# A change to a kernel

A Trainium2 kernel in Tile for eight cores. Each change is traced through the code before it is run; then its result is given, and at the end why.

## The inputs

From the reference program:

~~~python
D_MODEL = 1024
BATCH = 1
SEQ = 1024
DEPTH = 1
ATTN_WIDTH = D_MODEL // 2
ATTN_HEAD_DIM = 64
ATTN_QK_DIM = ATTN_HEAD_DIM // 2
ATTN_HEADS = ATTN_WIDTH // ATTN_HEAD_DIM
POOL_WIDTH = D_MODEL // 4
POOL_WINDOWS = (2, 4, 8, 16)
POOL_GROUPS = len(POOL_WINDOWS)
POOL_GROUP_DIM = POOL_WIDTH // POOL_GROUPS
CONV_WIDTH = D_MODEL // 4
CONV_GROUPS = 4
CONV_K = 3
MIX_WIDTH = ATTN_WIDTH + POOL_WIDTH + CONV_WIDTH
IN_WIDTH = 3 * ATTN_WIDTH + POOL_WIDTH + 3 * CONV_WIDTH
D_FF = ((8 * D_MODEL // 3 + 255) // 256) * 256
Q_BLOCK = 128
EPS = 1e-6
kernel_name = "hymba_style_diffattn_pool_shortconv_encoder"
_drawn_inputs = setup_float32
def setup_float32(seed: int = 0) -> dict:
    key = jax.random.key(0)
    ks = jax.random.split(key, 20)
    f32 = jnp.float32
    n = lambda k, shape, s: jax.random.normal(k, shape, f32) * s
    return {
        "x": n(ks[0], (BATCH, SEQ, D_MODEL), 1.0),
        "c": n(ks[1], (BATCH, D_MODEL), 1.0),
        "w_ada": n(ks[2], (DEPTH, D_MODEL, 6 * D_MODEL), D_MODEL ** -0.5),
        "b_ada": n(ks[3], (DEPTH, 6 * D_MODEL), 0.02),
        "g_mix": 1.0 + n(ks[4], (DEPTH, D_MODEL), 0.1),
        "w_in": n(ks[5], (DEPTH, D_MODEL, IN_WIDTH), D_MODEL ** -0.5),
        "lambda_q1": n(ks[6], (DEPTH, ATTN_QK_DIM), 0.1),
        "lambda_k1": n(ks[7], (DEPTH, ATTN_QK_DIM), 0.1),
        "lambda_q2": n(ks[8], (DEPTH, ATTN_QK_DIM), 0.1),
        "lambda_k2": n(ks[9], (DEPTH, ATTN_QK_DIM), 0.1),
        "g_subln": 1.0 + n(ks[10], (DEPTH, ATTN_WIDTH), 0.1),
        "w_pool": n(ks[11], (DEPTH, POOL_GROUPS, POOL_GROUP_DIM, POOL_GROUP_DIM), POOL_GROUP_DIM ** -0.5),
        "pool_scale": 1.0 + n(ks[12], (DEPTH, POOL_WIDTH), 0.1),
        "conv_w": n(ks[13], (DEPTH, CONV_K, CONV_WIDTH), 0.5),
        "w_out": n(ks[14], (DEPTH, MIX_WIDTH, D_MODEL), MIX_WIDTH ** -0.5),
        "g_ffn": 1.0 + n(ks[15], (DEPTH, D_MODEL), 0.1),
        "w_gate_up": n(ks[16], (DEPTH, D_MODEL, 2 * D_FF), D_MODEL ** -0.5),
        "w_down": n(ks[17], (DEPTH, D_FF, D_MODEL), D_FF ** -0.5),
        "g_final": 1.0 + n(ks[18], (D_MODEL,), 0.1),
    }
def setup_float32(seed=0):
    import zlib
    import numpy as np
    out = dict(_drawn_inputs(seed))
    spreads = {}
    factors = {'lambda_q1': 8.0, 'lambda_k1': 8.0, 'lambda_q2': 6.15, 'lambda_k2': 8.0}
    for name, (base, spread) in spreads.items():
        noise = np.random.default_rng([zlib.crc32(name.encode()), seed]).standard_normal(out[name].shape)
        drawn = base * np.exp(spread * noise) if base else spread * noise
        out[name] = __import__('jax').numpy.asarray(drawn.astype(out[name].dtype))
    for name, factor in factors.items():
        out[name] = (out[name] * factor).astype(out[name].dtype)
    return out
def setup_inputs():
    return {k: jnp.asarray(v).astype(jnp.bfloat16) for k, v in setup_float32(0).items()}
~~~

## The kernel

This version passes the check below.

~~~python
import contextlib
import numpy as np
import ml_dtypes
from concourse import bass, mybir
from concourse.libnrt import PhysicalAddress, logical_to_physical_core_id
from concourse.replica_groups import get_dma_mask_from_physical
BF = mybir.dt.bfloat16
F32 = mybir.dt.float32
AF = mybir.ActivationFunctionType
ALU = mybir.AluOpType
AX = mybir.AxisListType
ds = bass.ds
EPS = 1e-6
LAMBDA_INIT = 0.2
QSCALE = 32 ** -0.5
GROUPS = [list(range(8))]
A8 = ("core_a", "core_b", "hbm")
def input_shard_spec():
    return {
        "x": (None, A8, None),
        "c": (None, A8),
        "w_ada": (None, A8, None),
        "g_subln": (None, A8),
    }
def _tables():
    bf = ml_dtypes.bfloat16
    pos = np.arange(1024)
    blk, r = (pos // 128) * 128.0, (pos % 128) * 1.0
    one = np.ones(1024)
    aug = np.zeros((8, 5, 4, 1024))
    ct = np.zeros((8, 128, 128))
    edge = np.zeros((8, 128, 258))
    for h in range(8):
        s = 2.0 ** (-(h + 1))
        aug[h, :, 0] = [0 * one, -s * blk, -s * r, one, one]
        aug[h, :, 1] = [one, one, one, s * blk, s * r]
        aug[h, :, 2] = [one, -one, -one, -s * blk, -s * r]
        aug[h, :, 3] = aug[h, :, 0]
        k = np.arange(128)[:, None]
        q = np.arange(128)[None, :]
        ct[h] = -2.0 * s * np.maximum(0, k - q)
        edge[h, :, 0] = float(h > 0)
        edge[h, :, 1] = float(h < 7)
        t = h * 128 + np.arange(128)
        for g, w in enumerate((2, 4, 8, 16)):
            lo = np.clip(t - w // 2, 0, 1024)
            hi = np.clip(t + w - w // 2, 0, 1024)
            b = 64 * (g % 2)
            edge[h, b:b + 64, 2 + 128 * (g // 2):130 + 128 * (g // 2)] = 1.0 / (hi - lo)
    return dict(
        aug=aug.astype(bf), ct=ct.astype(bf),
        ident=np.eye(128).astype(bf), edge=edge.astype(np.float32),
    )
def kernel(tc, ins, outs):
    with contextlib.ExitStack() as es:
        _body(tc, ins, outs, es)
def _body(tc, ins, outs, es):
    nc = tc.nc
    T = {k: nc.inline_tensor(v, name="tab_" + k) for k, v in _tables().items()}
    x, w_in, w_ada = ins["x"][0], ins["w_in"][0], ins["w_ada"][0]
    w_out, w_gu, w_dn = ins["w_out"][0], ins["w_gate_up"][0], ins["w_down"][0]
    out = outs[0][0]
    PE, ACT, DVE, POOL, SP = nc.tensor, nc.scalar, nc.vector, nc.gpsimd, nc.sync
    SYNC = mybir.DependencyInfo(mybir.DependencyClass.Sync, mybir.DependencyReason.DATA)
    per = es.enter_context(tc.sbuf_pool(name="per", bufs=1))
    wk = es.enter_context(tc.sbuf_pool(name="wk", bufs=2))
    wts = es.enter_context(tc.sbuf_pool(name="wts", bufs=1))
    early = contextlib.ExitStack()
    ea = early.enter_context(tc.sbuf_pool(name="ea", bufs=1))
    mid = es.enter_context(tc.sbuf_pool(name="mid", bufs=1, side="right"))
    wpo = es.enter_context(tc.sbuf_pool(name="wpo", bufs=1, side="right"))
    attn = contextlib.ExitStack()
    at_ = attn.enter_context(tc.sbuf_pool(name="at_", bufs=1, side="right"))
    es.enter_context(tc.manual_schedule())
    ACT.preload_act_table_set("natural_log_exp_and_others")
    wz = per.tile([128, 512], BF, name="wz")
    DVE.memset(wz[:], 0.0)
    xo = per.tile([128, 1024], BF, name="xo")
    SP.dma_start(out=xo[:], in_=x)
    crow = per.tile([1, 128], BF, name="crow")
    SP.dma_start(out=crow[:], in_=ins["c"][:, :])
    ident = per.tile([128, 128], BF, name="ident")
    SP.dma_start(out=ident[:], in_=T["ident"][:, :])
    wa = ea.tile([128, 48, 128], BF, name="wa")
    adav = w_ada.rearrange("p (m c) -> p m c", c=128)
    SP.dma_start(out=wa[:, 0:16, :], in_=adav[:, 0:16, :])
    pid = SP.partition_id()
    pid_g = POOL.partition_id()
    G = ea.tile([128, 2, 10, 512], BF, name="G")
    Gv = G[:].rearrange("p a r (j c) -> p a r j c", c=128)
    for a in range(2):
        POOL.memset(Gv[:, a, 0, :, 120:128], 0.0)
        POOL.memset(Gv[:, a, 9, :, 0:8], 0.0)
    sm = per.tile([72, 128], BF, name="sm")
    for (o, n, src) in ((0, 48, ins["b_ada"][0]), (48, 8, ins["g_mix"][0]), (56, 8, ins["g_ffn"][0]),
                        (64, 6, ins["conv_w"][0].rearrange("k c -> (k c)")), (70, 2, ins["pool_scale"][0])):
        POOL.dma_start(out=sm[o:o + n, :], in_=src.rearrange("(a p) -> a p", p=128))
    wbd = mid.tile([128, 2, 128], BF, name="wbd")
    POOL.memset(wbd[:], 0.0)
    QK = at_.tile([128, 3, 1024], BF, name="QK")
    DVE.memset(QK[:].rearrange("p a b -> p (a b)").bitcast(F32), 0.0)
    nmt = [at_.tile([128, 128], BF, name=f"nm{b}") for b in range(2)]
    for b in range(2):
        DVE.memset(nmt[b][:], 0.0)
    KR = [slice(64 * p, 64 * p + 64) for p in range(2)]
    wr = ea.tile([128, 8, 192], BF, name="wr")
    for s in range(3):
        SP.dma_start(out=wr[:, :, s * 64:(s + 1) * 64],
                     in_=w_in[:, ds(pid * 64 + s * 512, 64)].rearrange("(j p) c -> p j c", p=128))
    for p in range(2):
        SP.dma_start(out=QK[64 * p + 32:64 * p + 37, :], in_=T["aug"][ds(pid, 1), :, 0:3, :].rearrange("o a b c -> (o a) b c"))
    CT = at_.tile([128, 128], BF, name="CT")
    SP.dma_start(out=CT[:], in_=T["ct"][ds(pid, 1)].rearrange("o a c -> (o a) c"))
    lv = per.tile([128, 4, 32], BF, name="lv")
    for i, nm in enumerate(("lambda_q1", "lambda_k1", "lambda_q2", "lambda_k2")):
        SP.dma_start(out=lv[:, i, :], in_=ins[nm][0].partition_broadcast(128))
    gb = per.tile([128, 64], BF, name="gb")
    SP.dma_start(out=gb[:], in_=ins["g_subln"][0].partition_broadcast(128))
    edge = mid.tile([128, 258], F32, name="edge")
    SP.dma_start(out=edge[:], in_=T["edge"][ds(pid, 1)].rearrange("o a b -> (o a) b"))
    for g in range(4):
        b = 64 * (g % 2)
        SP.dma_start(out=wbd[b:b + 64, g // 2, b:b + 64], in_=ins["w_pool"][0, g])
    bulk, issued = [], []
    wpc = wpo.tile([128, 8, 1024], BF, name="wpc", offset=0)
    wo = wpo.tile([128, 8, 1024], BF, name="wo", offset=16384)
    NT = [(i * 512, 512) for i in range(5)] + [(2560, 256)]
    NF = len(NT)
    gsrc = w_gu.rearrange("(j p) c -> p j c", p=128)
    wg, wd = {}, {}
    def q_wpc(o):
        bulk.append(lambda: SP.dma_start(out=wpc[:, :, o:o + 256], in_=w_in[:, 1536 + o:1792 + o].rearrange("(j p) c -> p j c", p=128)))
    q_wpc(0)
    for h in range(2):
        bulk.append(lambda h=h: SP.dma_start(out=wa[:, 16 + 16 * h:32 + 16 * h, :], in_=adav[:, 16 + 16 * h:32 + 16 * h, :]))
    for o in (256, 512, 768):
        q_wpc(o)
    for h in range(4):
        bulk.append(lambda h=h: SP.dma_start(out=wo[:, 2 * h:2 * h + 2, :], in_=w_out[256 * h:256 * h + 256, :].rearrange("(j p) c -> p j c", p=128)))
    def q_gu(pool, i):
        def go(b, h):
            o, n = NT[i]
            if i not in wg:
                wg[i] = pool().tile([128, 2, 8, n], BF, name=f"wg{i}")
            return SP.dma_start(out=wg[i][:, b, 4 * h:4 * h + 4], in_=gsrc[:, 4 * h:4 * h + 4, 2816 * b + o:2816 * b + o + n])
        for b in range(2):
            for h in range(2):
                bulk.append(lambda b=b, h=h: go(b, h))
    def q_dn(i):
        def go(h):
            o, n = NT[i]
            nj = n // 128
            if i not in wd:
                wd[i] = (pools["late1"].tile([128, nj, 1024], BF, name=f"wd{i}") if i < 4 else
                         wpo.tile([128, nj, 1024], BF, name=f"wd{i}", offset=20480 + 8192 * (i - 4)))
            s = slice(h * nj // 2, (h + 1) * nj // 2)
            return SP.dma_start(out=wd[i][:, s], in_=w_dn[o + s.start * 128:o + s.stop * 128, :].rearrange("(j p) c -> p j c", p=128))
        for h in range(2):
            bulk.append(lambda h=h: go(h))
    pools = {}
    for i in range(NF):
        q_gu((lambda: wts) if i < 4 else (lambda: pools["late2"]) if i == 4 else (lambda: pools["late1"]), i)
        if i > 0:
            q_dn(i - 1)
    q_dn(NF - 1)
    gfb = per.tile([128, 1024], BF, name="gfb")
    bulk.append(lambda: SP.dma_start(out=gfb[:], in_=ins["g_final"][:].partition_broadcast(128)))
    def pump(n, after=None):
        for _ in range(min(n, len(bulk))):
            d = bulk.pop(0)()
            if len(issued) >= 3:
                tc.add_manual_dep(d.ins, issued[-3].ins.name, SYNC, reason="pace")
            if after is not None:
                tc.add_manual_dep(d.ins, after.ins.name, SYNC, reason="gate")
                after = None
            issued.append(d)
    eps = per.tile([128, 1], F32, name="eps")
    DVE.memset(eps[:], EPS)
    one11 = per.tile([1, 1], BF, name="one11")
    DVE.memset(one11[:], 1.0)
    vaug = at_.tile([128, 8, 2, 65], BF, name="vaug")
    DVE.memset(vaug[:, :, :, 64:65], 1.0)
    def rsqrt(dst, ss, n, tag, bias=eps):
        ln = wk.tile([128, dst.shape[1]], F32, name="ln", tag="ln" + tag)
        ACT.activation(out=ln[:], in_=ss, func=AF.Ln, bias=bias[:], scale=1.0 / n)
        return ACT.activation(out=dst, in_=ln[:], func=AF.Exp, scale=-0.5)
    xoT = per.tile([128, 8, 128], BF, name="xoT")
    madA = ea.tile([128, 8, 16], F32, name="madA")
    madB = per.tile([128, 8, 32], F32, name="madB")
    mpA = per.tile([128, 16], F32, name="mpA")
    mpB = per.tile([128, 32], F32, name="mpB")
    smT = per.tile([128, 72], F32, name="smT")
    modsA = per.tile([128, 16], F32, name="modsA")
    modsB = per.tile([128, 32], F32, name="modsB")
    A1 = per.tile([128, 8], F32, name="A1")
    A2 = per.tile([128, 8], F32, name="A2")
    sh1b = per.tile([128, 8], BF, name="sh1b")
    ps = es.enter_context(tc.psum_pool(name="ps", bufs=1))
    BK = 2048
    pst = ps.tile([128, 512], F32, name="pst", offset=0)
    tp = [ps.tile([128, 4, 128], BF, name=f"tp{a}", offset=(1 + a) * BK) for a in range(2)]
    smp = ps.tile([128, 72], BF, name="smp", offset=3 * BK)
    pq = [ps.tile([128, 512], F32, name=f"pq{h}", offset=(4 + h) * BK) for h in range(2)]
    pvb = ps.tile([128, 64], F32, name="pvb", offset=3 * BK)
    pv = ps.tile([128, 8, 64], F32, name="pv", offset=6 * BK)
    def warm(pt, n):
        for _ in range(n):
            PE.matmul(pt[:], lhsT=wz[:, 0:128], rhs=wz[:], start=True, stop=True)
    dmy = ps.tile([128, 512], F32, name="dmy", offset=7 * BK)
    warm(dmy, 5)
    PE.matmul(pst[:, 0:1], lhsT=crow[:], rhs=one11[:], start=True, stop=True)
    warm(dmy, 2)
    ce = per.tile([128, 1], F32, name="ce")
    cact = per.tile([128, 1], BF, name="cact")
    ss = per.tile([128, 2], F32, name="ss")
    sst = per.tile([128, 1], F32, name="sst")
    rs = per.tile([128, 1], F32, name="rs")
    junk = wk.tile([128, 1024], BF, name="junk", bufs=1)
    xs = wk.tile([128, 1024], BF, name="xs", bufs=1)
    ACT.activation(out=junk[:, 0:512], in_=xo[:, 0:512], func=AF.Square, accum_out=ss[:, 0:1])
    DVE.scalar_tensor_tensor(out=junk[:, 512:1024], in0=xo[:, 512:1024], scalar=1.0, in1=xo[:, 512:1024],
                             op0=ALU.mult, op1=ALU.mult, accum_out=ss[:, 1:2])
    DVE.tensor_tensor(out=sst[:], in0=ss[:, 0:1], in1=ss[:, 1:2], op=ALU.add)
    rsqrt(rs[:], sst[:], 1024, "x")
    ACT.activation(out=ce[:], in_=pst[:, 0:1], func=AF.Exp, scale=-1.0)
    for h in range(2):
        DVE.tensor_scalar(out=xs[:, h * 512:(h + 1) * 512], in0=xo[:, h * 512:(h + 1) * 512], scalar1=rs[:], scalar2=None, op0=ALU.mult)
    DVE.tensor_scalar(out=ce[:], in0=ce[:], scalar1=1.0, scalar2=None, op0=ALU.add)
    DVE.reciprocal(out=ce[:], in_=ce[:])
    DVE.tensor_tensor(out=cact[:], in0=pst[:, 0:1], in1=ce[:], op=ALU.mult)
    for j in range(8):
        PE.transpose(out=tp[j // 4][:, j % 4, :], in_=xs[:, j * 128:(j + 1) * 128], identity=ident[:])
    for m in range(16):
        PE.matmul(pst[:, 16 + m:17 + m], lhsT=wa[:, m, :], rhs=cact[:], start=True, stop=True)
    warm(dmy, 2)
    PE.transpose(out=smp[:], in_=sm[:], identity=ident[0:72, 0:72])
    warm(dmy, 3)
    DVE.tensor_copy(out=xoT[:, 0:4, :], in_=tp[0][:])
    ACT.copy(out=xoT[:, 4:8, :], in_=tp[1][:])
    DVE.tensor_copy(out=mpA[:], in_=pst[:, 16:32])
    ACT.copy(out=smT[:], in_=smp[:])
    with tc.collective(replica_groups=GROUPS, shared_outs=[madA[:], G[:, 0, 1:9, :], G[:, 1, 1:9, 0:256], G[:, 1, 1:9, 256:512]], sems=4) as cc:
        s0, s1, s2, s3 = cc.sems
        pat = "R p f -> S p R f"
        i0 = cc.remote_dma_broadcast_einops(madA[:], mpA[:], remote_sem=s0, repeat=pat)
        i1 = cc.remote_dma_broadcast_einops(G[:, 0, 1:9, :], xoT[:, 0:4, :].rearrange("p a b -> p (a b)"), remote_sem=s1, repeat=pat)
        i2 = cc.remote_dma_broadcast_einops(G[:, 1, 1:9, 0:256], xoT[:, 4:6, :].rearrange("p a b -> p (a b)"), remote_sem=s2, repeat=pat)
        i3 = cc.remote_dma_broadcast_einops(G[:, 1, 1:9, 256:512], xoT[:, 6:8, :].rearrange("p a b -> p (a b)"), remote_sem=s3, repeat=pat)
        cc.wait_inc(s0, i0, acquire=[madA[:]])
        cc.wait_inc(s1, i1, acquire=[G[:, 0, 1:9, :]])
        cc.wait_inc(s2, i2, acquire=[G[:, 1, 1:9, 0:256]])
        cc.wait_inc(s3, i3, acquire=[G[:, 1, 1:9, 256:512]])
    DVE.tensor_reduce(out=modsA[:], in_=madA[:].rearrange("p r m -> p m r"), axis=AX.X, op=ALU.add)
    DVE.tensor_tensor(out=modsA[:], in0=modsA[:], in1=smT[:, 0:16], op=ALU.add)
    DVE.scalar_tensor_tensor(out=A1[:], in0=modsA[:, 8:16], scalar=1.0, in1=smT[:, 48:56], op0=ALU.add, op1=ALU.mult)
    gate = DVE.tensor_copy(out=sh1b[:], in_=modsA[:, 0:8])
    pump(10, after=gate)
    ws = ea.tile([128, 8, 192], BF, name="ws")
    for j in range(8):
        if j % 5 < 3:
            DVE.tensor_scalar(out=ws[:, j, :], in0=wr[:, j, :], scalar1=A1[:, j:j + 1], scalar2=None, op0=ALU.mult)
        else:
            ACT.activation(out=ws[:, j, :], in_=wr[:, j, :], func=AF.Copy, scale=A1[:, j:j + 1])
    for j in range(8):
        PE.matmul(pst[:, 64:65], lhsT=wr[:, j, 0:128], rhs=sh1b[:, j:j + 1], start=(j == 0), stop=(j == 7))
    for j in range(8):
        PE.matmul(pvb[:], lhsT=sh1b[:, j:j + 1].to_broadcast([128, 128]), rhs=wr[:, j, 128:192], start=(j == 0), stop=(j == 7))
    warm(dmy, 2)
    qkb = per.tile([128, 1], F32, name="qkb")
    qkbs = per.tile([128, 1], F32, name="qkbs")
    vb = per.tile([128, 64], F32, name="vb")
    vbl = per.tile([128, 64], F32, name="vbl")
    DVE.tensor_copy(out=qkb[:], in_=pst[:, 64:65])
    DVE.tensor_scalar(out=qkbs[:], in0=qkb[:], scalar1=QSCALE, scalar2=None, op0=ALU.mult)
    DVE.tensor_copy(out=vb[:], in_=pvb[:])
    hown = mid.tile([128, 8, 144], BF, name="hown")
    for j in range(8):
        DVE.tensor_scalar(out=hown[:, j, 8:136], in0=xoT[:, j, :], scalar1=A1[:, j:j + 1], scalar2=modsA[:, j:j + 1],
                          op0=ALU.mult, op1=ALU.add)
    lp = per.tile([128, 2, 32], F32, name="lp")
    ls = per.tile([128, 2], F32, name="ls")
    neglam = per.tile([128, 1], F32, name="neglam")
    gbs = per.tile([128, 64], F32, name="gbs")
    lv2 = lv[:].rearrange("p (a b) f -> p a b f", b=2)
    DVE.tensor_tensor(out=lp[:], in0=lv2[:, :, 0, :], in1=lv2[:, :, 1, :], op=ALU.mult)
    DVE.tensor_reduce(out=ls[:], in_=lp[:], axis=AX.X, op=ALU.add)
    def qk(j0, j1, h):
        for j in range(j0, j1):
            last = PE.matmul(pq[h][:], lhsT=ws[:, j, 0:128], rhs=Gv[:, j // 4, 1 + 4 * h:5 + 4 * h, j % 4, :],
                             start=(j == 0), stop=(j == 7), skip_group_check=True)
        return last
    qk(0, 4, 1)
    qk(0, 4, 0)
    qk(4, 6, 1)
    qk(4, 6, 0)
    qk(6, 8, 1)
    qk(6, 8, 0)
    halo = mid.tile([128, 8, 2, 8], BF, name="halo")
    for a in range(2):
        js = slice(4 * a, 4 * a + 4)
        POOL.tensor_copy(out=halo[:, js, 0, :], in_=Gv[:, a, ds(pid_g, 1), :, 120:128].rearrange("p o j c -> p (o j) c"))
        POOL.tensor_copy(out=halo[:, js, 1, :], in_=Gv[:, a, ds(pid_g + 2, 1), :, 0:8].rearrange("p o j c -> p (o j) c"))
    hv = halo[:].rearrange("p j s c -> p j (s c)")
    POOL.tensor_tensor(out=hv, in0=hv, in1=A1[:].unsqueeze(2).to_broadcast([128, 8, 16]), op=ALU.mult)
    POOL.tensor_tensor(out=hv, in0=hv, in1=modsA[:, 0:8].unsqueeze(2).to_broadcast([128, 8, 16]), op=ALU.add)
    for e in range(2):
        POOL.tensor_scalar(out=hown[:, :, 136 * e:136 * e + 8], in0=halo[:, :, e, :], scalar1=edge[:, e:e + 1],
                           scalar2=None, op0=ALU.mult)
    def groups(p):
        return slice(64 * p, 64 * p + 32), slice(64 + 32 * p, 96 + 32 * p), slice(32 * p, 32 * p + 32)
    def evac_q(h, p, a, b):
        D, RK, RQ = groups(p)
        ACT.activation(out=QK[D, 0, h * 512 + a:h * 512 + b], in_=pq[h][RQ, a:b], func=AF.Identity, bias=qkbs[RQ, :], scale=QSCALE)
    def evac_k(h, p):
        D, RK, RQ = groups(p)
        sl = slice(h * 512, (h + 1) * 512)
        if h == 1:
            ACT.activation(out=QK[D, 1, sl], in_=pq[h][RK, :], func=AF.Identity, bias=qkb[RK, :])
        else:
            DVE.tensor_scalar(out=QK[D, 1, sl], in0=pq[h][RK, :], scalar1=qkb[RK, :], scalar2=None, op0=ALU.add)
        POOL.tensor_copy(out=QK[D, 2, sl], in_=QK[D, 1, sl])
    for p in range(2):
        evac_q(1, p, 384, 512)
    for h in (1, 0):
        for p in range(2):
            evac_k(h, p)
    ACT.activation(out=ls[:], in_=ls[:], func=AF.Exp)
    for p in range(2):
        evac_q(1, p, 0, 384)
    for p in range(2):
        evac_q(0, p, 0, 512)
    DVE.scalar_tensor_tensor(out=neglam[:], in0=ls[:, 1:2], scalar=-LAMBDA_INIT, in1=ls[:, 0:1],
                             op0=ALU.add, op1=ALU.subtract)
    POOL.tensor_scalar(out=vbl[:], in0=vb[:], scalar1=neglam[:], scalar2=None, op0=ALU.mult)
    POOL.tensor_tensor(out=vb[:], in0=vb[:], in1=vbl[:], op=ALU.add)
    POOL.tensor_scalar(out=gbs[:], in0=gb[:], scalar1=1.0 - LAMBDA_INIT, scalar2=None, op0=ALU.mult)
    def vproj(i0, i1):
        for i in range(i0, i1):
            for j in range(8):
                PE.matmul(pv[:, i, :], lhsT=Gv[:, j // 4, 1 + i, j % 4, :], rhs=ws[:, j, 128:192],
                          start=(j == 0), stop=(j == 7))
    xf = xs[:].bitcast(F32)
    asend = per.tile([128, 8, 64], BF, name="asend")
    arecv = per.tile([128, 8, 64], BF, name="arecv")
    mixT = per.tile([128, 8, 128], BF, name="mixT")
    gt1b = per.tile([128, 1024], BF, name="gt1b")
    gt2b = per.tile([128, 1024], BF, name="gt2b")
    AT = at_.tile([128, 8, 64], F32, name="AT")
    asq = per.tile([128, 8], F32, name="asq")
    ars = per.tile([128, 8], F32, name="ars")
    mb = per.tile([128, 32], BF, name="mb")
    up = mid.tile([128, 2, 144], F32, name="up")
    cv = mid.tile([128, 2, 3, 144], F32, name="cv")
    yc = mid.tile([128, 2, 128], F32, name="yc")
    Stiles = {}
    red = {}
    PT = {}
    def S(t, h):
        qt = 7 - t
        s = Stiles[t, h] = ps.tile([128, 2, 512], F32, name="S", offset=0, bufs=2)
        qs = slice(qt * 128, (qt + 1) * 128)
        a, b = h * 512, (h + 1) * 512
        d0, d1 = qt * 128, (qt + 1) * 128
        e, z = min(b, d0), max(a, d1)
        diag = a <= d0 < b
        for k0, k1, slot, dg in ((a, e, 1, False), (z, b, 2, False), (d0, d1 if diag else d0, 1, True)):
            if k0 < k1:
                for p in range(2):
                    PE.matmul(s[:, p, k0 - a:k1 - a], lhsT=QK[KR[p], 0, qs], rhs=QK[KR[p], slot, k0:k1], start=True, stop=not dg)
        if diag:
            for p in range(2):
                PE.matmul(s[:, p, d0 - a:d1 - a], lhsT=CT[:], rhs=ident[:], start=False, stop=True)
    def mx(t, h, maps=slice(0, 2)):
        if t not in red:
            red[t] = wk.tile([128, 2, 2], F32, name="red")
        DVE.tensor_reduce(out=red[t][:, maps, h], in_=Stiles[t, h][:, maps], axis=AX.X, op=ALU.max)
    nms = {}
    def nmax(t, p0=0, p1=2):
        nms[t] = nmt[t % 2]
        DVE.tensor_reduce(out=nms[t][:, 32 + 64 * p0:64 * p1 - 31:64], in_=red[t][:, p0:p1, :], axis=AX.X, op=ALU.max, negate=True)
    OB = {}
    def ob():
        if not OB:
            OB[0] = ps.tile([128, 512], F32, name="OB", offset=7 * BK)
        return OB[0]
    Qm = {}
    def mr(t):
        qt = 7 - t
        PE.matmul(ob()[:, 260:388], lhsT=ident[:], rhs=QK[:, 0, qt * 128:(qt + 1) * 128], start=True, stop=False)
        PE.matmul(ob()[:, 260:388], lhsT=nms[t][:], rhs=ident[:], start=False, stop=True)
    def mrc(t, R=slice(0, 128)):
        if t not in Qm:
            Qm[t] = at_.tile([128, 128], BF, name="Qm", bufs=2)
        ACT.copy(out=Qm[t][R, :], in_=ob()[R, 260:388])
    ST = {}
    def st(t, g, maps=(0, 1)):
        qt = 7 - t
        for p in maps:
            ST[t, g, p] = ps.tile([128, 4, 128], F32, name="ST", offset=4 * BK, bufs=3)
        for ki in range(4):
            kt = 4 * g + ki
            ks = slice(kt * 128, (kt + 1) * 128)
            for p in maps:
                PE.matmul(ST[t, g, p][:, ki, :], lhsT=QK[KR[p], 2 if kt > qt else 1, ks], rhs=Qm[t][KR[p], :],
                          start=True, stop=(kt != qt))
            if kt == qt:
                for p in maps:
                    PE.matmul(ST[t, g, p][:, ki, :], lhsT=ident[:], rhs=CT[:], start=False, stop=True)
    def ex(t, g, maps=(0, 1)):
        if t not in PT:
            PT[t] = at_.tile([128, 2, 8, 128], BF, name="PT", bufs=2)
        for p in maps:
            ACT.activation(out=PT[t][:, p, 4 * g:4 * g + 4, :], in_=ST.pop((t, g, p))[:], func=AF.Exp)
    def pvm(t, p):
        o = 130 * (t % 2)
        for kt in range(8):
            PE.matmul(ob()[:, o + 65 * p:o + 65 * p + 65], lhsT=PT[t][:, p, kt, :], rhs=vaug[:, kt, p, :],
                      start=(kt == 0), stop=(kt == 7))
        if p == 1:
            PT.pop(t)
    OS = {}
    def oc(t):
        o = 130 * (t % 2)
        OS[t] = wk.tile([128, 2, 65], F32, name="OS", bufs=3)
        ACT.copy(out=OS[t][:].rearrange("q p c -> q (p c)"), in_=ob()[:, o:o + 130])
    def comb(t):
        O = ob()[:, 130 * (t % 2):130 * (t % 2) + 130].rearrange("q (p c) -> q p c", p=2)
        rc = wk.tile([128, 2], F32, name="rc")
        DVE.reciprocal(out=rc[:], in_=O[:, :, 64])
        yield
        tt = wk.tile([128, 64], F32, name="tt")
        DVE.scalar_tensor_tensor(out=tt[:], in0=O[:, 0, 0:64], scalar=rc[:, 0:1], in1=vb[:], op0=ALU.mult, op1=ALU.add)
        yield
        DVE.scalar_tensor_tensor(out=AT[:, 7 - t, :], in0=O[:, 1, 0:64], scalar=rc[:, 1:2], in1=tt[:], op0=ALU.mult, op1=ALU.add)
        yield
        jk = wk.tile([128, 64], F32, name="jk")
        DVE.scalar_tensor_tensor(out=jk[:], in0=AT[:, 7 - t, :], scalar=1.0, in1=AT[:, 7 - t, :], op0=ALU.mult, op1=ALU.mult,
                                 accum_out=asq[:, 7 - t:8 - t])
        yield
    SQ = at_.tile([128, 6, 64], F32, name="SQ")
    def comb_pool(t):
        O = OS.pop(t)
        rc = wk.tile([128, 2], F32, name="rc")
        DVE.reciprocal(out=rc[:], in_=O[:, :, 64])
        POOL.tensor_scalar(out=AT[:, 7 - t, :], in0=O[:, 0, 0:64], scalar1=rc[:, 0:1], scalar2=None, op0=ALU.mult)
        v = wk.tile([128, 64], F32, name="cmb")
        POOL.tensor_scalar(out=v[:], in0=O[:, 1, 0:64], scalar1=rc[:, 1:2], scalar2=None, op0=ALU.mult)
        POOL.tensor_tensor(out=v[:], in0=v[:], in1=vb[:], op=ALU.add)
        POOL.tensor_tensor(out=AT[:, 7 - t, :], in0=AT[:, 7 - t, :], in1=v[:], op=ALU.add)
        POOL.tensor_tensor(out=SQ[:, 4 - t, :], in0=AT[:, 7 - t, :], in1=AT[:, 7 - t, :], op=ALU.mult)
    def squares(a, b):
        DVE.tensor_reduce(out=asq[:, a:b], in_=SQ[:, a - 3:b - 3, :], axis=AX.X, op=ALU.add)
    def subln(a, b):
        n = b - a
        sc = xf[:, 0:64 * n].rearrange("p (n f) -> p n f", f=64)
        DVE.tensor_tensor(out=sc, in0=AT[:, a:b, :], in1=ars[:, a:b].unsqueeze(2).to_broadcast([128, n, 64]), op=ALU.mult)
        return DVE.tensor_tensor(out=asend[:, a:b, :], in0=sc, in1=gbs[:].unsqueeze(1).to_broadcast([128, n, 64]), op=ALU.mult)
    pada = {}
    def ada(m0, m1):
        if not pada:
            pada[0] = ob()[:, 388:420]
        for m in range(m0, m1):
            PE.matmul(pada[0][:, m:m + 1], lhsT=wa[:, 16 + m, :], rhs=cact[:], start=True, stop=True)
    def ada_send():
        ACT.copy(out=mpB[:], in_=pada[0])
        with tc.collective(replica_groups=GROUPS, shared_outs=[madB[:]], sems=1) as cc:
            inc = cc.remote_dma_broadcast_einops(madB[:], mpB[:], remote_sem=cc.sems[0], repeat="R p f -> S p R f")
            cc.wait_inc(cc.sems[0], inc, acquire=[madB[:]])
    mt = xf[:, 0:128].rearrange("p (a b) -> p a b", b=32)
    def mods():
        POOL.tensor_tensor(out=mt, in0=madB[:, 0:4], in1=madB[:, 4:8], op=ALU.add)
        POOL.tensor_tensor(out=mt[:, 0:2], in0=mt[:, 0:2], in1=mt[:, 2:4], op=ALU.add)
        POOL.tensor_tensor(out=modsB[:], in0=mt[:, 0], in1=mt[:, 1], op=ALU.add)
        POOL.tensor_tensor(out=modsB[:], in0=modsB[:], in1=smT[:, 16:48], op=ALU.add)
        POOL.tensor_copy(out=mb[:], in_=modsB[:])
        POOL.tensor_tensor(out=A2[:], in0=modsB[:, 16:24], in1=smT[:, 56:64], op=ALU.mult)
        POOL.tensor_tensor(out=A2[:], in0=A2[:], in1=smT[:, 56:64], op=ALU.add)
    def rows(pt, m0, n):
        for m in range(n):
            PE.transpose(out=pt[:, m * 128:(m + 1) * 128], in_=mb[:, m0 + m:m0 + m + 1].to_broadcast([128, 128]), identity=ident[:])
    s2t = mid.tile([128, 2, 143], F32, name="s2t")
    s4t = mid.tile([128, 2, 141], F32, name="s4t")
    s8t = mid.tile([128, 137], F32, name="s8t")
    s16t = mid.tile([128, 129], F32, name="s16t")
    dT = mid.tile([128, 2, 128], BF, name="dT")
    def f_pool():
        POOL.tensor_tensor(out=s2t[:], in0=up[:, :, 0:143], in1=up[:, :, 1:144], op=ALU.add)
        POOL.tensor_tensor(out=s4t[:], in0=s2t[:, :, 0:141], in1=s2t[:, :, 2:143], op=ALU.add)
        POOL.tensor_tensor(out=s8t[:], in0=s4t[:, 1, 0:137], in1=s4t[:, 1, 4:141], op=ALU.add)
        POOL.tensor_tensor(out=s16t[:], in0=s8t[:, 0:129], in1=s8t[:, 8:137], op=ALU.add)
        tot = [s2t[0:64, 0, 7:135], s4t[64:128, 0, 6:134], s8t[0:64, 4:132], s16t[64:128, 0:128]]
        for g in range(4):
            P = slice(64 * (g % 2), 64 * (g % 2) + 64)
            m_ = wk.tile([128, 128], F32, name="m_")
            c0 = 2 + 128 * (g // 2)
            POOL.tensor_tensor(out=m_[P, :], in0=tot[g], in1=edge[P, c0:c0 + 128], op=ALU.mult)
            POOL.tensor_tensor(out=dT[P, g // 2, :], in0=m_[P, :], in1=up[P, g // 2, 8:136], op=ALU.subtract)
    def conv():
        u = wk.tile([128, 2, 144], F32, name="u", bufs=1)
        DVE.tensor_tensor(out=u[:], in0=cv[:, :, 1, :], in1=cv[:, :, 0, :], op=ALU.mult)
        for t in range(2):
            ACT.activation(out=yc[:, t, :], in_=u[:, t, 7:135], func=AF.Copy, scale=smT[:, 64 + t:65 + t])
        for k in (1, 2):
            for t in range(2):
                DVE.scalar_tensor_tensor(out=yc[:, t, :], in0=u[:, t, 7 + k:135 + k], scalar=smT[:, 64 + 2 * k + t:65 + 2 * k + t],
                                         in1=yc[:, t, :], op0=ALU.mult, op1=ALU.add)
        DVE.tensor_tensor(out=mixT[:, 6:8, :], in0=yc[:], in1=cv[:, :, 2, 8:136], op=ALU.mult)
    def f_wbd():
        pt = ps.tile([128, 256], F32, name="wbp", offset=4 * BK)
        for t in range(2):
            PE.matmul(pt[:, t * 128:(t + 1) * 128], lhsT=wbd[:, t, :], rhs=dT[:, t, :], start=True, stop=True)
        yield
        for t in range(2):
            ACT.activation(out=mixT[:, 4 + t, :], in_=pt[:, t * 128:(t + 1) * 128], func=AF.Copy, scale=smT[:, 70 + t:71 + t])
    pcv = {}
    def pcm(t, n):
        if t not in pcv:
            pcv[t] = ps.tile([128, 3, 144], F32, name=f"pcv{t}", offset=(3 - t) * BK)
        m = (6, 4, 2)[n] + t
        for j in range(8):
            PE.matmul(pcv[t][:, n, :], lhsT=wpc[:, j, m * 128:(m + 1) * 128], rhs=hown[:, j, :], start=(j == 0), stop=(j == 7))
    def scale_out(j, eng=DVE):
        eng.tensor_tensor(out=wo[:, j, :], in0=wo[:, j, :], in1=gt1b[:], op=ALU.mult)
    pcu = ps.tile([128, 2, 144], F32, name="pcu", offset=5 * BK)
    def pcum(m):
        for j in range(8):
            PE.matmul(pcu[:, m, :], lhsT=wpc[:, j, m * 128:(m + 1) * 128], rhs=hown[:, j, :], start=(j == 0), stop=(j == 7))
    vproj(0, 4)
    S(0, 1)
    S(0, 0)
    vproj(4, 6)
    pcum(0)
    mx(0, 1, slice(0, 1))
    mx(0, 0, slice(0, 1))
    nmax(0, 0, 1)
    mr(0)
    mrc(0, slice(0, 64))
    mx(0, 1, slice(1, 2))
    mx(0, 0, slice(1, 2))
    nmax(0, 1, 2)
    pcum(1)
    st(0, 0, (0,))
    S(1, 1)
    ACT.copy(out=up[:], in_=pcu[:])
    f_pool()
    ex(0, 0, (0,))
    mr(0)
    mrc(0, slice(64, 128))
    vproj(6, 8)
    S(1, 0)
    st(0, 0, (1,))
    ada(0, 16)
    ACT.copy(out=vaug[:, :, 0, 0:64], in_=pv[:])
    ex(0, 0, (1,))
    ACT.activation(out=vaug[:, :, 1, 0:64], in_=pv[:], func=AF.Copy, scale=neglam[:])
    for t in range(8):
        if t > 0:
            mr(t)
            mrc(t)
            ex(t - 1, 1, (1,))
            if t < 7:
                S(t + 1, 0)
        if t < 7:
            mx(t + 1, 1)
            mx(t + 1, 0)
            nmax(t + 1)
        if t > 0:
            st(t, 0)
            ex(t, 0)
        if t < 6:
            S(t + 2, 1)
        if t == 7:
            squares(4, 8)
            rsqrt(ars[:, 4:8], asq[:, 4:8], 64, "a")
            pcm(0, 0)
        if t > 0:
            pvm(t - 1, 0)
            pvm(t - 1, 1)
        if t == 0:
            ada(16, 32)
            ada_send()
        if 0 < t < 6:
            oc(t - 1)
        st(t, 1)
        ex(t, 1, (0,))
        if t == 1:
            early.close()
            pools["late1"] = es.enter_context(tc.sbuf_pool(name="late1", bufs=1, reuse_waits="tile"))
            pump(13)
        if 1 < t < 7:
            comb_pool(t - 2)
        if t == 3:
            mods()
        if t == 6:
            grow = ps.tile([128, 1024], BF, name="grow", offset=0)
            rows(grow, 0, 8)
            for _ in comb(5):
                pass
        if t == 7:
            for h in range(2):
                DVE.tensor_copy(out=gt1b[:, 512 * h:512 * h + 512], in_=grow[:, 512 * h:512 * h + 512])
            for k in (2, 3, 6, 7):
                scale_out(k, POOL)
            pcm(0, 1)
    for k in (4, 5):
        scale_out(k)
    subln(4, 8)
    for _ in comb(6):
        pass
    squares(3, 4)
    ex(7, 1, (1,))
    scale_out(0)
    pvm(7, 0)
    pvm(7, 1)
    for _ in f_wbd():
        pass
    pcm(0, 2)
    PARTS = ((0, 512), (512, 256), (768, 256))
    py = [ps.tile([128, w], F32, name=f"py{h}", offset=h * BK) for h, (c, w) in enumerate(PARTS)]
    def out_proj(lhs, rhs, h, start=False, stop=False):
        c, w = PARTS[h]
        PE.matmul(py[h][:], lhsT=lhs, rhs=rhs[:, c:c + w], start=start, stop=stop, skip_group_check=True)
    rsqrt(ars[:, 1:4], asq[:, 1:4], 64, "a")
    ACT.copy(out=cv[:, 0], in_=pcv[0][:])
    for _ in comb(7):
        pass
    rsqrt(ars[:, 0:1], asq[:, 0:1], 64, "a")
    subln(1, 4)
    sent = DVE.scalar_tensor_tensor(out=asend[:, 0, :], in0=AT[:, 0, :], scalar=ars[:, 0:1], in1=gbs[:], op0=ALU.mult, op1=ALU.mult)
    for n in range(3):
        pcm(1, n)
    for h in range(3):
        out_proj(ident[:], xo, h, start=True)
    attn.close()
    pools["late2"] = es.enter_context(tc.sbuf_pool(name="late2", bufs=1, side="right", reuse_waits="tile"))
    with tc.collective(replica_groups=GROUPS, shared_outs=[arecv[:]], sems=1) as cc:
        inc = cc.remote_dma_broadcast_einops(arecv[:], asend[:], remote_sem=cc.sems[0], rearrange="R p S f -> S p R f")
        cc.wait_inc(cc.sems[0], inc, acquire=[arecv[:]])
    h2T = xoT
    pa = ps.tile([128, 4, 128], BF, name="pa", offset=4 * BK)
    dm = ps.tile([128, 512], F32, name="dmy2", offset=4 * BK)
    prow = [ps.tile([128, 512], BF, name=f"prow{h}", offset=(5 + h) * BK) for h in range(2)]
    av = arecv[:].rearrange("p r f -> p (r f)")
    pump(100, after=sent)
    ACT.copy(out=cv[:, 1], in_=pcv[1][:])
    scale_out(1)
    conv()
    s1v = per.tile([128, 3], F32, name="s1v")
    for h in range(3):
        out_proj(mixT[:, 4, :], wo[:, 4, :], h)
    for j in range(4):
        PE.transpose(out=pa[:, j, :], in_=av[:, j * 128:(j + 1) * 128], identity=ident[:])
    for h in range(3):
        out_proj(mixT[:, 5, :], wo[:, 5, :], h)
    for j in (0, 2):
        ACT.copy(out=mixT[:, j:j + 2, :], in_=pa[:, j:j + 2, :])
    for h in range(3):
        for j in (0, 1, 2, 3, 7, 6):
            out_proj(mixT[:, j, :], wo[:, j, :], h, stop=(j == 6))
        jk2 = wk.tile([128, 1024], BF, name="junk", bufs=1)
        w = PARTS[h][1]
        ACT.activation(out=jk2[:, 0:w], in_=py[h][:], func=AF.Square, accum_out=s1v[:, h:h + 1])
    for h in range(2):
        rows(prow[h], 24 + 4 * h, 4)
    x1h = wpo.tile([128, 1024], BF, name="x1h", offset=0)
    pre = per.tile([128, 2], F32, name="pre")
    r1 = per.tile([128, 1], F32, name="r1")
    dr = per.tile([128, 128], BF, name="dr")
    def fold(sv):
        DVE.tensor_tensor(out=pre[:, 0:1], in0=sv[:, 0:1], in1=sv[:, 1:2], op=ALU.add)
        DVE.tensor_scalar(out=pre[:, 1:2], in0=pre[:, 0:1], scalar1=1.0 / 1024, scalar2=EPS, op0=ALU.mult, op1=ALU.add)
    DVE.tensor_copy(out=x1h[:, 0:512], in_=py[0][:])
    fold(s1v)
    DVE.tensor_copy(out=x1h[:, 512:768], in_=py[1][:])
    DVE.tensor_copy(out=x1h[:, 768:1024], in_=py[2][:])
    rsqrt(r1[:], s1v[:, 2:3], 1024, "1", bias=pre[:, 1:2])
    ACT.activation(out=dr[:], in_=ident[:], func=AF.Copy, scale=r1[:])
    warm(dm, 3)
    pa2 = [ps.tile([128, 4, 128], F32, name=f"pa2{b}", offset=(3 + 4 * b) * BK) for b in range(2)]
    for j in range(8):
        PE.matmul(pa2[j % 2][:, j // 2, :], lhsT=x1h[:, j * 128:(j + 1) * 128], rhs=dr[:], start=True, stop=True)
    warm(dm, 2)
    for j in range(8):
        b, k = j % 2, j // 2
        if b == 0:
            DVE.tensor_scalar(out=h2T[:, j, :], in0=pa2[b][:, k, :], scalar1=A2[:, j:j + 1], scalar2=modsB[:, 8 + j:9 + j],
                              op0=ALU.mult, op1=ALU.add)
        else:
            ACT.activation(out=h2T[:, j, :], in_=pa2[b][:, k, :], func=AF.Identity, scale=A2[:, j:j + 1],
                           bias=modsB[:, 8 + j:9 + j])
    for h in range(2):
        DVE.tensor_copy(out=gt2b[:, h * 512:(h + 1) * 512], in_=prow[h][:])
    ACT.preload_act_table_set("silu_and_others")
    pgu = [[ps.tile([128, 4, 128], F32, name=f"pgu{b}{i}", offset=(4 + 2 * i + b) * BK) for b in range(2)] for i in range(2)]
    pd = py
    aT = {}
    def gateup(i):
        o, n = NT[i]
        nj = n // 128
        t = pgu[i % 2]
        for b in range(2):
            for f in range(nj):
                for j in range(8):
                    PE.matmul(t[b][:, f, :], lhsT=wg[i][:, b, j, f * 128:(f + 1) * 128], rhs=h2T[:, j, :],
                              start=(j == 0), stop=(j == 7))
        sg = wk.tile([128, 4, 128], F32, name="sg")
        ACT.activation(out=sg[:, 0:nj], in_=t[0][:, 0:nj], func=AF.Silu)
        aT[i] = wk.tile([128, 4, 128], BF, name="aT", bufs=3)
        for k in {2: (0,), 3: (1, 2), 4: (3,), 5: (4, 5)}.get(i, ()):
            scale_dn(k)
        DVE.tensor_tensor(out=aT[i][:, 0:nj], in0=t[1][:, 0:nj], in1=sg[:, 0:nj], op=ALU.mult)
    def scale_dn(i):
        nj = NT[i][1] // 128
        for a in range(0, nj, 2):
            DVE.tensor_tensor(out=wd[i][:, a:a + 2], in0=wd[i][:, a:a + 2],
                              in1=gt2b[:].unsqueeze(1).to_broadcast([128, 2, 1024]), op=ALU.mult)
    def down(i, h):
        c, w = PARTS[h]
        nj = NT[i][1] // 128
        for j in range(nj):
            PE.matmul(pd[h][:], lhsT=aT[i][:, j, :], rhs=wd[i][:, j, c:c + w],
                      start=False, stop=(i == NF - 1 and j == nj - 1), skip_group_check=True)
    for i in range(NF):
        gateup(i)
        if i >= 2:
            for h in range(3):
                down(i - 2, h)
    ACT.preload_act_table_set("natural_log_exp_and_others")
    ev = [wpo.tile([128, 7, 256], BF, name=f"ev{q}", offset=4096 * q) for q in range(4)]
    evs = wpo.tile([128, 4, 256], BF, name="evs", offset=16384)
    xg = [gt1b[:].bitcast(F32), mixT[:].rearrange("p a b -> p (a b)").bitcast(F32)]
    s2v = per.tile([128, 3], F32, name="s2v")
    for h, (c, w) in enumerate(PARTS):
        down(NF - 2, h)
        down(NF - 1, h)
        jk2 = wk.tile([128, 1024], BF, name="junk", bufs=1)
        ACT.activation(out=jk2[:, 0:w], in_=pd[h][:], func=AF.Square, accum_out=s2v[:, h:h + 1])
        if h < 2:
            DVE.tensor_tensor(out=xg[h][:, 0:w], in0=pd[h][:], in1=gfb[:, c:c + w], op=ALU.mult)
    r2 = per.tile([128, 1], F32, name="r2")
    fold(s2v)
    rsqrt(r2[:], s2v[:, 2:3], 1024, "1", bias=pre[:, 1:2])
    c, w = PARTS[2]
    DVE.tensor_tensor(out=xg[1][:, 256:512], in0=pd[2][:], in1=gfb[:, c:c + w], op=ALU.mult)
    for q in range(4):
        part = xg[q // 2][:, (q % 2) * 256:(q % 2) * 256 + 256]
        if q % 2 == 0:
            DVE.tensor_scalar(out=evs[:, q, :], in0=part, scalar1=r2[:], scalar2=None, op0=ALU.mult)
        else:
            ACT.activation(out=evs[:, q, :], in_=part, func=AF.Copy, scale=r2[:])
    with tc.collective(replica_groups=GROUPS, shared_outs=[e[:] for e in ev], sems=4) as cc:
        for arm in tc.SwitchCoreId([mybir.EngineType.Pool], n=128):
            r = arm.logical % 8
            phys = [logical_to_physical_core_id(arm.logical - r + k, arm.node_id_4) for k in range(8)]
            masks = [get_dma_mask_from_physical(p, phys[0]) for p in phys]
            root = PhysicalAddress.from_phys(phys[0], node_id=arm.node_id_4)
            if r == 0:
                cc.wait_entry_barrier(synchronizes=[e[:] for e in ev])
                for q in range(4):
                    cc.wait_inc(cc.sems[q], sum(bin(m).count("1") for m in masks[1:]), acquire=[ev[q][:]])
            else:
                for q in range(4):
                    cc.remote_dma(ev[q][:, r - 1, :], evs[:, q, :], remote_sem=cc.sems[q], pid=root.pnc,
                                  routing_id=root.rid, dma_engine_mask=masks[r])
    for q in (0, 2):
        SP.dma_start(out=out[0:128, q * 256:q * 256 + 512].rearrange("p (q f) -> p q f", q=2), in_=evs[:, q:q + 2, :], cond=(pid == 0))
    for q in range(4):
        SP.dma_start(out=out[128:1024, q * 256:(q + 1) * 256].rearrange("(r p) f -> p r f", p=128), in_=ev[q][:], cond=(pid == 0))
~~~

## The check

Each version is built for the chip and then run in the instruction-level simulator with its race detector on. The run must end, and the outputs must be finite and agree with the reference within bounds. A version can fail by a data race, a semaphore race, a deadlock, NaN or inf, wrong values, a read of memory that it has not written, or a refusal by the build. The simulator fills memory that was never written with NaN and refuses most reads of bytes that still belong to an earlier tile. Tile gives a tile its slot at its first write; tiles of one tag take their slots in the order in which the code first writes them, while other ready work may be reordered; a deadlock over slots is found when the kernel is built.

## Change 1, to the kernel above

~~~diff
--- before.py
+++ after.py
@@ -586,7 +586,7 @@
         if t == 1:
             early.close()
             pools["late1"] = es.enter_context(tc.sbuf_pool(name="late1", bufs=1, reuse_waits="tile"))
-            pump(13)
+            pump(11)
         if 1 < t < 7:
             comb_pool(t - 2)
         if t == 3:
@@ -604,23 +604,22 @@
             pcm(0, 1)
     for k in (4, 5):
         scale_out(k)
-    subln(4, 8)
     for _ in comb(6):
         pass
     squares(3, 4)
+    subln(4, 8)
     ex(7, 1, (1,))
-    scale_out(0)
+    rsqrt(ars[:, 1:4], asq[:, 1:4], 64, "a")
+    pcm(0, 2)
     pvm(7, 0)
     pvm(7, 1)
     for _ in f_wbd():
         pass
-    pcm(0, 2)
     PARTS = ((0, 512), (512, 256), (768, 256))
     py = [ps.tile([128, w], F32, name=f"py{h}", offset=h * BK) for h, (c, w) in enumerate(PARTS)]
     def out_proj(lhs, rhs, h, start=False, stop=False):
         c, w = PARTS[h]
         PE.matmul(py[h][:], lhsT=lhs, rhs=rhs[:, c:c + w], start=start, stop=stop, skip_group_check=True)
-    rsqrt(ars[:, 1:4], asq[:, 1:4], 64, "a")
     ACT.copy(out=cv[:, 0], in_=pcv[0][:])
     for _ in comb(7):
         pass
@@ -643,11 +642,16 @@
     av = arecv[:].rearrange("p r f -> p (r f)")
     pump(100, after=sent)
     ACT.copy(out=cv[:, 1], in_=pcv[1][:])
-    scale_out(1)
+    for k in (0, 1):
+        scale_out(k)
     conv()
     s1v = per.tile([128, 3], F32, name="s1v")
+    for h in range(2):
+        rows(prow[h], 24 + 4 * h, 4)
+        ACT.copy(out=gt2b[:, h * 512:(h + 1) * 512], in_=prow[h][:])
     for h in range(3):
         out_proj(mixT[:, 4, :], wo[:, 4, :], h)
+    warm(ps.tile([128, 512], F32, name="dmy3", offset=7 * BK), 6)
     for j in range(4):
         PE.transpose(out=pa[:, j, :], in_=av[:, j * 128:(j + 1) * 128], identity=ident[:])
     for h in range(3):
@@ -660,8 +664,6 @@
         jk2 = wk.tile([128, 1024], BF, name="junk", bufs=1)
         w = PARTS[h][1]
         ACT.activation(out=jk2[:, 0:w], in_=py[h][:], func=AF.Square, accum_out=s1v[:, h:h + 1])
-    for h in range(2):
-        rows(prow[h], 24 + 4 * h, 4)
     x1h = wpo.tile([128, 1024], BF, name="x1h", offset=0)
     pre = per.tile([128, 2], F32, name="pre")
     r1 = per.tile([128, 1], F32, name="r1")
@@ -688,8 +690,6 @@
         else:
             ACT.activation(out=h2T[:, j, :], in_=pa2[b][:, k, :], func=AF.Identity, scale=A2[:, j:j + 1],
                            bias=modsB[:, 8 + j:9 + j])
-    for h in range(2):
-        DVE.tensor_copy(out=gt2b[:, h * 512:(h + 1) * 512], in_=prow[h][:])
     ACT.preload_act_table_set("silu_and_others")
     pgu = [[ps.tile([128, 4, 128], F32, name=f"pgu{b}{i}", offset=(4 + 2 * i + b) * BK) for b in range(2)] for i in range(2)]
     pd = py
@@ -701,8 +701,9 @@
         for b in range(2):
             for f in range(nj):
                 for j in range(8):
-                    PE.matmul(t[b][:, f, :], lhsT=wg[i][:, b, j, f * 128:(f + 1) * 128], rhs=h2T[:, j, :],
-                              start=(j == 0), stop=(j == 7))
+                    for bb in (((0, 1) if b == 0 else ()) if i == 0 and f == 0 else (b,)):
+                        PE.matmul(t[bb][:, f, :], lhsT=wg[i][:, bb, j, f * 128:(f + 1) * 128], rhs=h2T[:, j, :],
+                                  start=(j == 0), stop=(j == 7))
         sg = wk.tile([128, 4, 128], F32, name="sg")
         ACT.activation(out=sg[:, 0:nj], in_=t[0][:, 0:nj], func=AF.Silu)
         aT[i] = wk.tile([128, 4, 128], BF, name="aT", bufs=3)
~~~

### Trace

1. The hunks in order.
 - `pump(13)` becomes `pump(11)`: splits the bulk DMA list elsewhere (wg2).
 - `subln(4, 8)` goes behind `squares(3, 4)` (xf, asend). `rsqrt(ars[:, 1:4]...)` goes ahead of `pvm(7, ...)` (tag lna). `pcm(0, 2)` goes ahead of it too (bank 3). `scale_out(0)` leaves this place.
 - After `pump(100)`, `scale_out(0)` and `scale_out(1)` run together (wo rows 0, 1).
 - `rows(prow[h])` (banks 5, 6) moves ahead of the out projection, with an ACT copy into gt2b instead of the later DVE copies.
 - A tile dmy3 in bank 7 takes six warm matmuls.
 - In `gateup(0)`, f = 0, the b = 0 and b = 1 groups interleave (banks 4, 5).

2. Pump counts. The list opens with wpc 1, wa 2, wpc 3, wo 4, which is ten, so `pump(10)` ends there. Then come gu0 (4), gu1 (4), dn0 (2), gu2 (4), dn1 (2). With 13, three of gu2's DMAs went out at t = 1; with 11, one does. Could the tile be made twice or a part be lost? `if i not in wg` makes wg2 at the eleventh and later calls reuse it. `pump(100, after=sent)` drains the list, so the other three parts are written before `gateup(2)` is traced. wd0 comes at entries 9 and 10, after late1 is opened in the line above. The order of issue on SP is unchanged; only the gate covers two more DMAs, and `sent` depends on none of them.

3. The DVE reorder. Does anything read what is not there yet? `squares(3, 4)` reads SQ[:, 0], which `comb_pool(4)` wrote at t = 6 (4 - t = 0). `subln(4, 8)` reads AT 4..7 (from comb_pool 3..0) and ars[4:8], set at t = 7. It shares xf columns 0:256 with `mods` and the later `subln(1, 4)`; those are accesses to one tile, which Tile orders as WAR and WAW. Nothing between the old and new place touches xf or asend.

4. The early rsqrt needs asq 1, 2, 3. `comb(5)` writes index 2, `comb(6)` index 1, `squares(3, 4)` index 3; all are traced earlier. Can ACT's in-order queue now block a party it waits on? ACT waits for DVE's `comb(6)` and squares. DVE's predecessors are `scale_out(4)` and `(5)`, which need gt1b and wo, and `comb(6)`, which needs `pvm(6)` from the loop body. None waits on a later ACT instruction: `ex(7, 1, (1,))`, which feeds `pvm(7, 1)`, is ahead of the rsqrt. Tag lna has two slots for three tiles; each tile is read by the Exp right behind its Ln, so the third use of the tag gets its slot back.

5. `pcm(0, 2)` ahead of `pvm(7, 0)`. Its writes are columns of pcv0 in bank 3, a tile first written at t = 7, after the S tiles there. The groups n = 0, 1, 2 finish one after another, so each start clears bits of finished groups only. The reader, `ACT.copy(out=cv[:, 0], ...)`, is still later.

6. Late `scale_out(0)` after `pump(100)`. That pump traces writes to wd4, at wpo bytes 20480..28672, and wd5, at 28672..32768, over wo at 16384..32768. Could wo rows 0 and 1 be lost, or the DMA wait in a circle? Rows 0 and 1 are bytes 16384..20480, outside both ranges. The release of wo depends on all its accessors, the `out_proj` reads included, and those already stood behind the pump; the new multiplication comes before them. It needs gt1b and wo data from the first pump, nothing queued on SP behind wd4. The first reader of row 0 is in the `for j in (0, 1, 2, 3, 7, 6)` loop, so the scaled bytes are there. No circle.

7. The moved rows. mb is written by `mods()` at t = 3. Banks 5 and 6 were last held by ST tiles (offset 4 banks, three slots: 4, 5, 6), whose last reader is `ex(7, 1, (1,))` on ACT, earlier. PE has before these rows `out_proj(ident[:], xo, 2, start=True)`, whose py2 lies in bank 2 over pcv1 and waits for `ACT.copy(out=cv[:, 1], ...)`. That ACT copy stands before the gt2b copies, so ACT is not held behind the PE work it must free. conv's ACT multiplications in between wait for DVE's u, which needs cv and the two scale_outs, all available. The order closes.

8. The ACT copy itself: a bf16 PSUM read into a bf16 SBUF tile. The Trainium skill's PSUM page lets ScalarE read any dtype at its element alignment, and the narrow-write restriction concerns writes into PSUM, not this SBUF destination. Each transpose writes 128 two-byte elements, even, at a word boundary. gt2b is first read in `scale_dn(0)` in `gateup(2)`, and both halves are written long before. Removing the DVE copies leaves no reader of prow later; pgu01 (bank 5) and pgu10 (bank 6) wait on the ACT reads instead.

9. dmy3 in bank 7. Is another tile alive there? OB is at the same offset; its last readers are the steps of `comb(7)`, traced before. pada is a view of OB, read in `ada_send`. So the OB release falls due before the warm, and DVE's `comb(7)` waits only on `pvm(7)`. pa2[1], also bank 7, is first written afterwards. wz is valid from the start. A start here clears bank 7 bits only, and the open py accumulations sit in banks 0, 1, 2; the skill's PSUM page gives the zero region as that bank and quadrants. The output is 512 fp32, one full bank.

10. gateup trips. i = 0, b = 0, f = 0: j = 0 starts t[0][:, 0] in bank 4 and t[1][:, 0] in bank 5; j = 7 stops both. f = 1..3 use (0,). Then b = 1: f = 0 gives the empty tuple, f = 1..3 give (1,). Each of the eight columns is computed once; for i > 0 the tuple is (b,). Does the second open group clear the first? The banks differ, so no. Would a group check object without `skip_group_check`? `st` at kt == qt opens ST for p = 0 and p = 1 in separate banks with stop=False before closing either, without that flag, so this form is accepted in printed code. Later starts for f = 1 in bank 5 clear bits of a finished group, whose data stay. wg0's up half is DMA-written in the t = 1 pump; h2T is complete.

11. Weighing. All moved producers still precede their readers, no PSUM bank is shared by open groups, and no queue waits on its own successor. The riskiest new access is the dmy3 warm over OB's bank, closed by `comb(7)` being the last traced reader of `ob()`; next is the ACT copy ahead of the pa evacuation, closed by the cv1 copy standing before it. The forecast is that the version passes.

Verdict before the run: it passes the check (chance of passing: 90 in 100).

### Result

The version passed the check.

## Why change 1 passed

A near version deadlocked:

~~~text
concourse.bass_interp.DeadlockException: Deadlock detected!
Tile pa_1241 (needed by I-1311, InstMatmult from kernel.py::656) is waiting for a slot of tag 'offset=8192 bytes=2048 bufs=1 align_bytes=32' of pool 'ps' (bufs=1); all of that tag's slots are held by dmy2_1242.
Tile wd4_1272 (needed by I-1273, InstDMACopy from kernel.py::157) is waiting for a slot of tag 'offset=20480 bytes=8192 bufs=1 align_bytes=32' of pool 'wpo' (bufs=1); live tiles on the bytes of that tag's free slots: wo_173.
If the tiles on a line above must be live at the same time, raise bufs= for their tag or give some of them another tag.
[cut]
~~~

From that version to this one:

~~~diff
--- before.py
+++ after.py
@@ -652,5 +652,5 @@
     for h in range(3):
         out_proj(mixT[:, 4, :], wo[:, 4, :], h)
-    warm(dm, 6)
+    warm(ps.tile([128, 512], F32, name="dmy3", offset=7 * BK), 6)
     for j in range(4):
         PE.transpose(out=pa[:, j, :], in_=av[:, j * 128:(j + 1) * 128], identity=ident[:])
~~~

The place most easily broken is the added six-matmul warm-up, which is traced before the first write to `pa`. The near version used `warm(dm, 6)` there. `dm` and `pa` both carry `offset=4 * BK`, and Tile gives a slot at the first write (a stated rule), so `dmy2` took bank 4 ahead of `pa`. `dm` is used again by `warm(dm, 3)` and `warm(dm, 2)`, and a tile is released only after all its accessors. The first of these stands behind the projections that read mixT, which is copied from `pa`. So `pa` waited for a release queued behind its own use. The message says this: `pa_1241` waits for offset 8192, "held by dmy2_1242". The `wd4_1272` line is likely a consequence: the `out_proj` reads of `wo_173` were stuck on the same PE queue.

The version here writes `ps.tile([128, 512], F32, name="dmy3", offset=7 * BK)`. That tile has only these six accessors. In bank 7 its predecessor `OB` is last read in `comb(7)`, and `pa2[1]` is first written later. `pa` then takes bank 4 first, and `dm` follows it at `warm(dm, 3)`, as in the kernel before the change.

On a chip. No chip run of this version is shown, and a pass in the simulator leaves that open.

The trace in hindsight. The forecast was right. Step 9 decided it: the bank 7 tile comes after `OB`'s last reader and before `pa2[1]`. It never sets `dm` against `pa` in bank 4, which is the order that broke the near version; so the neighbouring hazard went unexamined. A false step: 8, "pgu01 (bank 5) and pgu10 (bank 6)"; by `name=f"pgu{b}{i}"` and `offset=(4 + 2 * i + b) * BK`, pgu10 is in bank 5 and pgu01 in bank 6. The conclusion stands, since both wait on the ACT reads of prow. The result settles step 10's doubt whether the group check accepts the two interleaved groups without `skip_group_check`.

To carry over. When a warm-up matmul is added ahead of a tile's first write, check whether its scratch tile shares that tile's offset and is used again later, behind work that needs the waiting tile.
